# Multi-layer decoder with differential, sparse, memory and stick-breaking attention blocks

A Trainium2 kernel in raw Bass, and a series of changes to it. Each change is traced through the code, then its result is given.

One program runs feed-forward layers, projections and several kinds of attention on 512 tokens, with matmul operands split into a rounded high part (`XH`, `WH`) and a remainder (`XL`, `WL`). Softmax attention goes through quads of four members: PE writes scores into banks 0 to 3, the vector engine takes maxima, the scalar engine exponentiates, PE transposes into banks 4 and 5, and `values` accumulates in banks 6 and 7 until `take` copies the bank out. Stick-breaking attention walks `SBSTEPS`: `sb_scores` fills one of six banks, `sb_round` puts a step's log term into one of eight slots of `XH`, `sb_tail` adds the terms of the same head's steps, `sb_weights` exponentiates, and `sb_values` accumulates. PE runs `sb_tail` four steps and `sb_values` six steps behind `sb_scores`. Counting semaphores such as `exp_done`, `sb_tri`, `sb_a` and `sb_pv` order each write against the reads on the other engines.

## The inputs

The reference program's inputs, by name, type and shape:

~~~text
x: float32 [1, 512, 1024]
ff1_norm_pre: float32 [1, 1024]
ff1_w_gate: float32 [1, 1024, 2816]
ff1_w_up: float32 [1, 1024, 2816]
ff1_w_down: float32 [1, 2816, 1024]
ff1_norm_post: float32 [1, 1024]
mix_norm_pre: float32 [1, 1024]
w_in: float32 [1, 1024, 2840]
lambda_q1: float32 [1, 64]
lambda_k1: float32 [1, 64]
lambda_q2: float32 [1, 64]
lambda_k2: float32 [1, 64]
diff_subln: float32 [1, 128]
cmp_pe_k: float32 [1, 32, 64]
cmp_k_w1: float32 [1, 2048, 256]
cmp_k_w2: float32 [1, 256, 64]
cmp_pe_v: float32 [1, 32, 64]
cmp_v_w1: float32 [1, 2048, 256]
cmp_v_w2: float32 [1, 256, 64]
w_out: float32 [1, 1024, 1024]
mix_norm_post: float32 [1, 1024]
ff2_norm_pre: float32 [1, 1024]
ff2_w_gate: float32 [1, 1024, 2816]
ff2_w_up: float32 [1, 1024, 2816]
ff2_w_down: float32 [1, 2816, 1024]
ff2_norm_post: float32 [1, 1024]
mem_2: float32 [1, 256, 1024]
mix_norm_2: float32 [2, 1024]
a_in_2: float32 [1, 1024, 2560]
conv_w_2: float32 [1, 3, 768]
b_in_2: float32 [1, 1024, 1024]
kv_norm_2: float32 [1024]
w_kv_shared_2: float32 [1024, 1536]
w_mem_kv_2: float32 [2, 1024, 512]
w_o_2: float32 [2, 1024, 1024]
ffn_norm_2: float32 [2, 1024]
w_gate_2: float32 [2, 1024, 2816]
w_up_2: float32 [2, 1024, 2816]
w_down_2: float32 [2, 2816, 1024]
mem_norm_2: float32 [1024]
final_norm_2: float32 [1024]
~~~

## The kernel

This version passes the check below. Parts that the changes do not touch are left out, as marked.

~~~python
from contextlib import ExitStack
import numpy as np
import concourse.bass as bass
from concourse import mybir
P = 128
S = 512
NT = S // P
D = 1024
KC = D // P
FF = 2816
FC = FF // P
M = 256
DH = 64
EPS = 1e-6
NEG = -1e30
SPW = 40.0
NCMP = 31
NG = 2
LAMBDA_INIT = 0.2
QSCALE = DH ** -0.5
RING = 4
LOADS = RING // 2
PARTS = [("mem", 8), ("gu0", 2 * FC), ("down0", FC),
# ... lines 24 to 31 left out
NUNITS = _u
NLOAD = -(-NUNITS // RING) * RING
GAINS = ["mem", "ff1_pre", "ff1_post", "mix_pre", "mix_post", "ff2_pre", "ff2_post",
         "mixA", "ffnA", "kv", "mixB", "ffnB", "final"]
GCOL = {g: KC * i for i, g in enumerate(GAINS)}
C_SUB = KC * len(GAINS)
C_LAM = C_SUB + 1
C_PE = C_LAM + 4
C_W2 = C_PE + 32
C_CONV = C_W2 + 256
NSMALL = C_CONV + 18
K_ONE, K_NEG, K_TRI, K_ID, K_PERM, K_MASK, K_COS, K_SIN, K_ROW = 0, 128, 256, 384, 512, 640, 768, 1280, 1792
NCONST = K_ROW + 32
B_ID, B_CAUSAL, B_STRICT, B_CMP = 0, 128, 256, 384
NCONSTB = B_CMP + NT * 32
NORMS = [("mem", KC), ("ff1_pre", KC), ("ff1_post", KC), ("mix_pre", KC),
# ... lines 48 to 55 left out
PROJ = {
# ... lines 57 to 64 left out
TURNED = ("mv", "dv", "vs", "vw", "gl", "sv")
ROTARY = ("dk", "ks", "kw", "dq", "nq")
JOBS = {}
# ... lines 68 to 86 left out
TAKEN = {p: max(x["t"] for x in v if "t" in x) + 1 for p, v in JOBS.items()}
FLIPS = {x["f"]: x for v in JOBS.values() for x in v if "f" in x}
XN = {n: i for i, n in enumerate(
    ["mem", "ff1", "proj1", "out1", "ff2", "projA", "outA", "ffnA", "kv", "projB", "outB", "ffnB"])}
XU = {n: i for i, n in enumerate(["ff1", "mix1", "ff2", "mixA", "ffnA", "mixB", "ffnB"])}
def attention_quads(part):
    out = []
    if part == "mix1":
        for c in range(4):
            out.append(dict(kind="diff", half=0, blocks=NT, first=True, last=True, end=True,
                            members=[dict(chunk=c, tile=i, blocks=i + 1) for i in range(NT - 1, -1, -1)]))
        for i in TILE_ORDER:
            for g in range(NG):
                for b, kind in enumerate(("sel", "cmp", "win")):
                    nb = 1 if kind == "cmp" else i + 1
                    out.append(dict(kind=kind, half=g, blocks=nb, first=b == 0, last=b == 2,
                                    end=b == 2 and g == NG - 1,
                                    members=[dict(chunk=4 + r, tile=i, blocks=nb, gate=3 * (r + 4 * g) + BRANCH[kind])
                                             for r in range(4)]))
    else:
        for c in range(6, 8):
            for h in range(2):
                out.append(dict(kind="mem", half=h, blocks=M // P, first=True, last=True, end=h == 1,
                                members=[dict(chunk=c, tile=i, blocks=M // P) for i in range(NT)]))
    return out
BRANCH = {"cmp": 0, "sel": 1, "win": 2}
def items_after(qs, t, m):
    return [(x, b) for i, x in enumerate(qs) for b in range(x["blocks"])
            if 4 * (i + 1) + 4 * (b + 1) // x["blocks"] - 1 + SHIFT == 4 * t + m]
def number_quads():
    plans, s, q, e, o = {}, 0, 0, 0, 0
    for part in ("mix1", "mixA", "mixB"):
        plans[part] = attention_quads(part)
        for x in plans[part]:
            x["q"], x["e"], x["o"] = q, e, o
            for m, y in enumerate(x["members"]):
                y.update(kind=x["kind"], half=x["half"], p=4 * q + m, s=s, m=m,
                         n=NCMP if x["kind"] == "cmp" else y["blocks"] * P)
                s += 2 if x["kind"] == "diff" else 1
            q += 1
            e += x["blocks"]
            o += x["end"]
    return plans, s
TILE_ORDER = (3, 0, 2, 1)
ATT, NSTEP = number_quads()
QUADS = [x for part in ("mix1", "mixA", "mixB") for x in ATT[part]]
SUB_AT = 6
TILE_END = {t: n for n, t in enumerate(t for t, x in enumerate(ATT["mix1"]) if x["end"] and t >= 4)}
SHIFT = 1
LAG_P = 1
LAG_C = 2
HID_TURN = [("kw", 0), ("nq", 2)]
POOL_X_AT = 2
EARLY = 6
SIDE = {"mem": 1, "ff1": 1, "proj1": 2, "ff2": 2, "projA": 2, "ffnA": 2, "kv": 2, "ffnB": 2}
SSQ_AT = {"mem": 2, "ff1": 2, "proj1": 3, "ff2": 3, "projA": 3, "ffnA": 3, "kv": 3, "ffnB": 3}
LAG_T = 4
LAG_V = 6
SBANKS = 6
def program(nc, xT, memT, wstream, small, consts, constsb, out):
    F, R, BF = mybir.dt.float32, mybir.dt.float32r, mybir.dt.bfloat16
    ALU, ACT, AX = mybir.AluOpType, mybir.ActivationFunctionType, mybir.AxisListType
    ctx = ExitStack()
    with ctx:
        def sb(name, shape, dt=F):
            return ctx.enter_context(nc.sbuf_tensor(name, shape, dt))
        def sem(name):
            return ctx.enter_context(nc.semaphore(name))
        X = sb("X", [P, KC, S])
        XH = sb("XH", [P, KC, S], R)
        XL = sb("XL", [P, KC, S], R)
        W = sb("WORK", [P, FC, S])
        RAW = sb("RAW", [P, RING, D])
        WH = sb("WH", [P, RING, KC, P], R)
        WL = sb("WL", [P, RING, KC, P], R)
        HH = sb("HH", [P, 2, S], R)
        HL = sb("HL", [P, 2, S], R)
        RSTD = sb("RSTD", [P, S])
        LNV = sb("LNV", [P, S])
        SQ = sb("SQ", [P, 2, S])
        TMP = sb("TMP", [P, 2, S])
        Y0 = sb("Y0", [P, S])
        SUMS = sb("SUMS", [P, 2, P], R)
        ACC = sb("ACC", [P, S])
        PB = sb("PB", [P, 4, S])
        PT = sb("PT", [P, 2, S])
        CST = sb("CST", [P, NCONST])
        CSB = sb("CSB", [P, NCONSTB], BF)
        SM = sb("SM", [P, NSMALL])
        MK = sb("MK", [P, 2, 2, M])
        MV = sb("MV", [P, 2, 2, M])
        NMAX = sb("NMAX", [P, NSTEP])
        RSUM = sb("RSUM", [P, NSTEP])
        REC = sb("REC", [P, NSTEP])
        GATE = sb("GATE", [P, NT, 24])
        LAM = sb("LAM", [P, 8])
        HID = sb("HID", [P, 2, 2, 2 * NCMP])
        KCT = sb("KCT", [P, 32])
        VC = sb("VC", [32, P])
        EPSB = sb("EPSB", [P, 1])
        PS = ctx.enter_context(nc.psum_tensor("PS", [P, 8, S], F))
        Q = W
        V_DIFF = W[:, 14:18, :]
        V_SEL = W[:, 18, :].rearrange("p (t c) -> p t c", t=NT)
        V_WIN = W[:, 19, :].rearrange("p (t c) -> p t c", t=NT)
        V_SB = W[:, 14:20, :].rearrange("p a b -> p (a b)").rearrange("p (t c) -> p t c", t=NT)
        ASLOT = [PB[:, 2, :], PB[:, 3, :], W[:, 20, :], W[:, 21, :]]
        ESLOT = [PT[:, 0, :], PT[:, 1, :], TMP[:, 0, :], TMP[:, 1, :]]
        PSLOT = [PB[:, m, :] for m in range(4)] + [W[:, 20, :], W[:, 21, :], Y0[:, :], ACC[:, :]]
        Z = W[:, 16:20, :].rearrange("p a b -> p (a b)").rearrange("p (t c) -> p t c", t=2)[:, :, 0:S + 2]
        BH = HH[:, :, :].rearrange("p a b -> p (a b)")[:, 0:16 * 2 * NCMP].rearrange("p (l n) -> p l n", l=16)
        BL = HL[:, :, :].rearrange("p a b -> p (a b)")[:, 0:16 * 2 * NCMP].rearrange("p (l n) -> p l n", l=16)
        BT = PT[:, :, :].rearrange("p a b -> p (a b)")[:, 0:16 * 2 * NCMP]
        ONES, NEGS, TRI = CST[:, K_ONE:K_ONE + P], CST[:, K_NEG:K_NEG + P], CST[:, K_TRI:K_TRI + P]
        IDF, PERM = CST[:, K_ID:K_ID + P], CST[:, K_PERM:K_PERM + P]
        COS, SIN = CST[:, K_COS:K_COS + S], CST[:, K_SIN:K_SIN + S]
        CSB_IN = W[:, 8:10, :].rearrange("p a b -> p (a b)")[:, 0:NCONSTB]
        IDB = CSB[:, B_ID:B_ID + P]
        def split_x(stage, k, cols=S):
            if stage == "mem":
                c, r = 4 + k // 2, slice((k % 2) * M, (k % 2 + 1) * M)
                return XH[:, c, r], XL[:, c, r]
            return XH[:, k, 0:cols], XL[:, k, 0:cols]
        def gain(name, k):
            return SM[:, GCOL[name] + k:GCOL[name] + k + 1]
# ... lines 212 to 261 left out
        conv_done = sem("conv_done")
        sb_qk, sb_clip, sb_exp, sb_ln = sem("sb_qk"), sem("sb_clip"), sem("sb_exp"), sem("sb_ln")
        sb_l, sb_hi, sb_lo = sem("sb_l"), sem("sb_hi"), sem("sb_lo")
        sb_tri, sb_a, sb_pv, sb_o = sem("sb_tri"), sem("sb_a"), sem("sb_pv"), sem("sb_o")
        sums_ready = sem("sums_ready")
        out_ready, stored = sem("out_ready"), sem("stored")
        SBSTEPS = [(2 * c + r, j) for c in range(6) for j in range(NT - 1, -1, -1) for r in range(2)]
        def y_wait(eng, part, k):
            if part.startswith("out"):
                eng.wait_ge(unit_done, U0[part] + k + 1)
            elif k < KC - 1:
                eng.wait_ge(y_done, (KC - 1) * int(part[-1]) + k + 1)
            else:
                eng.wait_ge(unit_done, U0[part] + FC)
        def flip_wait(eng, f):
            eng.wait_ge(turned if FLIPS[f]["kind"] in TURNED else roped, FLIPS[f]["c"])
# ... lines 278 to 320 left out
            def update_x(part):
                for k in range(KC):
                    pool.wait_ge(y_scaled, KC * POSTS.index(part) + k + 1)
                    pool.tensor_tensor(X[:, k, :], X[:, k, :], TMP[:, k % 2, :],
                                       ALU.add).then_inc(x_ready, 1)
# ... lines 326 to 340 left out
        def _(act):
# ... lines 342 to 351 left out
            def unit(u, i=None):
                act.wait_ge(unit_done, u + 1 if i is None else i * RING + (u + 1))
            def tables():
                act.preload_act_table_set("natural_log_exp_and_others")
            def round_x(src, gain_name, ready, chunks=range(KC)):
                for k in chunks:
                    ready(k)
                    act.activation(split_x(gain_name, k)[0], src(k), ACT.Copy, scale=gain(gain_name, k)
                                   ).then_inc(xh_ready, 1)
            def squares(name, src, n, ready=None, cols=S):
                for k in range(n):
                    if ready:
                        ready(k)
                    if k >= 2:
                        act.wait_ge(sq_added, ADD0[name] + max(k - 2, 1))
                    act.activation(SQ[:, k % 2, 0:cols], src(k), ACT.Square).then_inc(sq_ready, 1)
            def rstd(name, n, bank, cols=S):
                act.wait_ge(ssq_done, NIDX[name] + 1)
                act.activation(LNV[:, 0:cols], PS[:, bank, 0:cols], ACT.Ln, bias=EPSB[:, 0:1],
                               scale=1.0 / (n * P)).then_inc(ln_done, 1)
                act.wait_ge(ln_done, NIDX[name] + 1)
                act.activation(RSTD[:, 0:cols], LNV[:, 0:cols], ACT.Exp, scale=-0.5).then_inc(rstd_ready, 1)
            def pre_norm(name, ready, before_last=None, chunks=range(KC)):
                def x(k):
                    return X[:, k, :]
                def wait(k):
                    if k == KC - 1 and before_last:
                        before_last()
                    ready(k)
# ... lines 381 to 395 left out
            def round_o(chunks, ready):
                for k in chunks:
                    ready(k)
                    act.activation(XH[:, k, :], W[:, k, :], ACT.Copy).then_inc(xh_ready, 1)
            def x_updated(stage):
                return lambda k: act.wait_ge(x_ready, KC * XU[stage] + k + 1)
            def xh_left(part, stage):
                def ready(k):
# ... lines 404 to 448 left out
            def refill(part, n, off=0):
                for u in range(U0[part] + off, U0[part] + off + n):
                    unit(u)
                    round_unit(u + RING)
            def attention(part):
                qs = ATT[part]
                def exps(y):
                    for j in range(2 if y["kind"] == "diff" else 1):
                        s, n, q = y["s"] + j, y["n"], y["p"] // 4
                        act.wait_ge(nmax_ready, s + 1)
                        if j:
                            dst = TMP[:, y["m"] % 2, 0:n]
                            if y["p"] >= 2:
                                act.wait_ge(p_ready, y["p"] - 1)
                        else:
                            dst = PSLOT[4 * (q % 2) + y["m"]][:, 0:n]
                            if q >= 2:
                                act.wait_ge(tr_done, QUADS[q - 2]["e"] + QUADS[q - 2]["blocks"])
                        act.activation(dst, PS[:, s % 4, 0:n], ACT.Exp, bias=NMAX[:, s:s + 1],
                                       accum_out=RSUM[:, s:s + 1]).then_inc(exp_done, 1)
                def store(x, b):
                    e = x["e"] + b
                    act.wait_ge(tr_done, e + 1)
                    if e >= 2:
                        act.wait_ge(pv_done, e - 1)
                    kp = NCMP if x["kind"] == "cmp" else P
                    c = b * P if x["kind"] == "diff" else 0
                    act.activation(PT[0:kp, e % 2, c:S], PS[0:kp, 4 + e % 2, c:S],
                                   ACT.Copy).then_inc(pt_ready, 1)
                for t in range(len(qs) + 2):
                    for m in range(4):
                        for x, b in items_after(qs, t, m):
                            store(x, b)
                        if t < len(qs):
                            exps(qs[t]["members"][m])
                    if part == "mix1" and t <= len(qs):
                        finish_heads(t)
            def split_tile(n):
                i = TILE_ORDER[n]
                act.wait_ge(o_taken, 4 + n + 1)
                act.activation(XH[:, 4:8, i * P:(i + 1) * P], W[:, 4:8, i * P:(i + 1) * P],
                               ACT.Copy).then_inc(xh_ready, 1)
            def finish_heads(t):
                h = t - SUB_AT
                if 0 <= h < 4:
                    act.wait_ge(o_taken, h + 1)
                    squares(f"sub{h}", lambda k: W[:, h, :], 1)
                if 0 <= h - 2 < 4:
                    act.wait_ge(sub_ready, h - 1)
                    act.activation(XH[:, h - 2, :], W[:, h - 2, :], ACT.Copy).then_inc(xh_ready, 1)
                if 0 <= h - 1 < 4:
                    rstd(f"sub{h - 1}", 1, 7)
                if t - 3 in TILE_END:
                    split_tile(TILE_END[t - 3])
# ... lines 503 to 520 left out
            def round_b(kv):
                act.wait_ge(b_tmp, 16 * (kv + 1))
                act.activation(HH[:, :, :].rearrange("p a b -> p (a b)")[:, 0:32 * NCMP], BT,
                               ACT.Copy).then_inc(b_hi, 1)
            def gelu(kv):
                act.wait_ge(hid_turned, kv + 1)
                src = PS[:, 7, 0:P].rearrange("p (h n) -> p h n", h=2)[:, :, 0:2 * NCMP]
                act.activation(HID[:, kv, :, :], src, ACT.Gelu_apprx_tanh).then_inc(hid_ready, 1)
            def raw_hidden():
                act.activation(Y0[0:2 * NCMP, 0:256], PS[0:2 * NCMP, 6, 0:256], ACT.Copy).then_inc(hid_raw, 1)
            def project(part):
                jobs = JOBS[part]
# ... lines 533 to 560 left out
            tables()
            def mem(k):
                return W[:, k // 2, (k % 2) * M:(k % 2 + 1) * M]
            round_unit(0)
# ... lines 565 to 585 left out
            act.wait_ge(cmp_done, 1)
            act.activation(KCT[:, 0:NCMP], PS[:, 6, 0:NCMP], ACT.Copy).then_inc(cmp_taken, 1)
            act.activation(VC[0:NCMP, :], PS[0:NCMP, 7, 0:P], ACT.Copy).then_inc(cmp_taken, 1)
            attention("mix1")
            split_tile(NT - 1)
# ... lines 591 to 611 left out
            def sb_exp_ln(t):
                e = ESLOT[t % 4][:, 0:S - SBSTEPS[t][1] * P]
                act.wait_ge(sb_clip, t + 1)
                act.activation(e, e, ACT.Exp).then_inc(sb_exp, 1)
                act.wait_ge(sb_exp, t + 1)
                act.activation(e, e, ACT.Ln, bias=1.0).then_inc(sb_ln, 1)
            def sb_round(t):
                w = S - SBSTEPS[t][1] * P
                act.wait_ge(sb_l, t + 1)
                if t >= 8:
                    act.wait_ge(sb_tri, t - 1)
                act.activation(XH[:, t % 8, 0:w], PB[:, t % 2, 0:w], ACT.Copy).then_inc(sb_hi, 1)
            def sb_weights(t):
                w = S - SBSTEPS[t][1] * P
                act.wait_ge(sb_tri, t + 1)
                if t >= 4:
                    act.wait_ge(sb_pv, t - 3)
                act.activation(ASLOT[t % 4][:, 0:w], PS[:, t % SBANKS, 0:w], ACT.Exp).then_inc(sb_a, 1)
            for t in range(n + LAG_T):
                if t >= LAG_T:
# ... lines 632 to 649 left out
        def _(pe):
            def three(o, wh, wl, xh, xl, start, stop):
                pe.matmul(o, wh, xh, start=start, stop=False)
                pe.matmul(o, wh, xl, start=False, stop=False)
                return pe.matmul(o, wl, xh, start=False, stop=stop)
            def have(u, i=None):
                pe.wait_ge(split_ready, u + 1 if i is None else i * RING + (u + 1))
            def features(u, bank, stage, cols=S, first=False, i=None):
                have(u, i)
                for k in range(KC):
                    if first:
                        pe.wait_ge(xn_ready, KC * XN[stage] + k + 1)
                    mm = three(PS[:, bank, 0:cols], WH[:, u % RING, k, :], WL[:, u % RING, k, :],
                               *split_x(stage, k, cols), k == 0, k == KC - 1)
                mm.then_inc(unit_done, 1)
            def side_by_side(units, stage, cols=S):
                for u, bank in units:
                    have(u)
                for k in range(KC):
                    pe.wait_ge(xn_ready, KC * XN[stage] + k + 1)
                    for u, bank in units:
                        mm = three(PS[:, bank, 0:cols], WH[:, u % RING, k, :], WL[:, u % RING, k, :],
                                   *split_x(stage, k, cols), k == 0, k == KC - 1)
                        if k == KC - 1:
                            mm.then_inc(unit_done, 1)
            def ssq(name, bank, cols=S):
                if name.startswith("sub"):
                    pe.wait_ge(sq_ready, SQ0[name] + 1)
                    src = SQ[:, 0, 0:cols]
                else:
                    pe.wait_ge(sq_added, ADD0[name] + KC - 1)
                    src = ACC[:, 0:cols]
                pe.matmul(PS[:, bank, 0:cols], ONES, src, start=True, stop=True).then_inc(ssq_done, 1)
            def gate_up(l, stage):
                u0 = U0[f"gu{l}"]
# ... lines 685 to 697 left out
            def down(l):
                u0 = U0[f"down{l}"]
                def step(k, order=range(KC), i=None):
# ... lines 701 to 704 left out
                    for c in order:
                        if k == 0 and c == 0:
                            pe.wait_ge(gu_free, FC * (l + 1))
                        mm = three(PS[:, c, :], WH[:, u % RING, c, :], WL[:, u % RING, c, :],
                                   HH[:, k % 2, :], HL[:, k % 2, :], k == 0, False)
                    mm.then_inc(unit_done, 1)
                step(0, (4, 5, 6, 7, 0, 1, 2, 3))
                step(1)
# ... lines 713 to 719 left out
                for c in range(KC + LAG_C):
                    for k, bank in ((FC - 2, c), (FC - 1, c - LAG_C)):
# ... lines 722 to 728 left out
                        if bank == KC - 1:
                            mm.then_inc(unit_done, 1)
                        elif k == FC - 1:
                            mm.then_inc(y_done, 1)
            def flip(x):
                f = x["f"]
                pe.wait_ge(taken, x["t"] + 1)
                if f >= 2:
                    flip_wait(pe, f - 2)
                if x["kind"] in ROTARY:
                    mm = pe.matmul(PS[:, 4 + f % 2, :], PERM, SQ[:, f % 2, :], start=True, stop=True)
                else:
                    for t in range(2 if x["kind"] == "mv" else NT):
                        mm = pe.transpose(PS[:, 4 + f % 2, t * P:(t + 1) * P], SQ[:, f % 2, t * P:(t + 1) * P], IDF)
                mm.then_inc(flipped, 1)
            def compress(x):
                kv, t, u = int(x["kind"] == "w1v"), x["j"], x["u"]
                have(u)
                if t == 0:
# ... lines 748 to 750 left out
                    else:
                        pe.wait_ge(rstd_ready, NIDX["mix_pre"] + 1)
                for n in range(4):
                    l = 4 * t + n
# ... lines 755 to 759 left out
                    mm = pe.matmul(o, BH[:, l, :], wl, start=False, stop=l == 15)
                mm.then_inc(unit_done, 1)
            def hidden_turned(kv):
                pe.wait_ge(hid_raw, kv + 1)
                for hc in range(2):
                    mm = pe.transpose(PS[:, 7, hc * DH:hc * DH + 2 * NCMP],
                                      Y0[0:2 * NCMP, hc * P:(hc + 1) * P], IDF[0:2 * NCMP, 0:2 * NCMP])
                mm.then_inc(hid_turned, 1)
            def project(part, stage, norm=None, cols=S):
                jobs = JOBS[part]
# ... lines 770 to 772 left out
                for i, x in enumerate(jobs):
# ... lines 774 to 784 left out
                    if i == SSQ_AT.get(stage, 1) - 1 and norm:
# ... lines 786 to 788 left out
                        if part == "mem":
                            pe.wait_ge(lam_prod, 1)
                            pe.matmul(PS[:, 6, 0:2], ONES, LAM[:, 0:2], start=True, stop=True).then_inc(lam_sum, 1)
                    if i >= 1 and "f" in jobs[i - 1]:
                        flip(jobs[i - 1])
                    if (x["kind"], x["j"]) in HID_TURN:
                        hidden_turned(HID_TURN.index((x["kind"], x["j"])))
                if "f" in jobs[-1]:
                    flip(jobs[-1])
            def scores(part, y):
                c, h, i = y["chunk"], y["half"], y["tile"]
                if part == "mix1" and y["s"] == 0:
                    pe.wait_ge(roped, 10)
                if y["p"] == 4 * 4:
                    pe.wait_ge(roped, 14)
                    pe.wait_ge(cmp_taken, 2)
                if y["kind"] == "diff":
                    pair_scores(y)
                    return
                for m in range(1):
                    s, n = y["s"] + m, y["n"]
                    if s >= 4:
                        pe.wait_ge(exp_done, s - 3)
                    half = m if y["kind"] == "diff" else h
                    r = slice(DH * half, DH * half + DH)
                    q = Q[r, c, i * P:(i + 1) * P]
                    if y["kind"] == "diff":
                        k = W[r, 8 + c, 0:n]
                    elif y["kind"] == "sel":
                        k = W[r, 12, 0:n]
                    elif y["kind"] == "win":
                        k = W[r, 13, 0:n]
                    elif y["kind"] == "cmp":
                        k = KCT[r, 0:n]
                    else:
                        k = MK[r, 0 if part == "mixA" else 1, c - 6, :]
                    masked = y["kind"] != "mem"
                    mm = pe.matmul(PS[:, s % 4, 0:n], q, k, start=True, stop=not masked)
                    if y["kind"] == "cmp":
                        mm = pe.matmul(PS[:, s % 4, 0:n], IDB, CSB[:, B_CMP + 32 * i:B_CMP + 32 * i + n],
                                       start=False, stop=True)
                    elif masked:
                        mm = pe.matmul(PS[:, s % 4, n - P:n], IDB, CSB[:, B_CAUSAL:B_CAUSAL + P],
                                       start=False, stop=True)
                    mm.then_inc(qk_done, 1)
            def pair_scores(y):
                c, i, n = y["chunk"], y["tile"], y["n"]
                if y["s"] >= 4:
                    pe.wait_ge(exp_done, y["s"] - 2)
                for m in range(2):
                    r = slice(DH * m, DH * m + DH)
                    pe.matmul(PS[:, (y["s"] + m) % 4, 0:n], Q[r, c, i * P:(i + 1) * P], W[r, 8 + c, 0:n],
                              start=True, stop=False)
                for m in range(2):
                    pe.matmul(PS[:, (y["s"] + m) % 4, n - P:n], IDB, CSB[:, B_CAUSAL:B_CAUSAL + P],
                              start=False, stop=True).then_inc(qk_done, 1)
            def transposes(x, b):
                e = x["e"] + b
                if e >= 2:
                    pe.wait_ge(pt_ready, e - 1)
                for y in x["members"]:
                    if b >= y["blocks"]:
                        continue
                    n = y["tile"] if x["kind"] == "diff" else y["m"]
                    if b == 0:
                        pe.wait_ge(p_ready, y["p"] + 1)
                    kp = NCMP if x["kind"] == "cmp" else P
                    src = PSLOT[4 * (x["q"] % 2) + y["m"]]
                    mm = pe.transpose(PS[0:kp, 4 + e % 2, n * P:(n + 1) * P], src[:, b * P:b * P + kp], IDF)
                mm.then_inc(tr_done, 1)
            def values(part, x, b):
                e, h = x["e"] + b, x["half"]
                c = x["members"][0]["chunk"]
                pe.wait_ge(pt_ready, e + 1)
                if x["first"] and h == 0 and b == 0 and x["o"] >= 2:
                    pe.wait_ge(o_taken, x["o"] - 1)
                if x["o"] == 5:
                    pe.wait_ge(ln_done, NIDX["sub3"] + 1)
                if x["o"] == 0:
                    pe.wait_ge(cmp_taken, 2)
                bank = 6 + x["o"] % 2
                kp = NCMP if x["kind"] == "cmp" else P
                f = slice(h * DH, (h + 1) * DH)
                o, n = PS[f, bank, :], 0
                if x["kind"] == "diff":
                    v, o, n = V_DIFF[:, b, c * P:(c + 1) * P], PS[:, bank, b * P:S], b * P
                elif x["kind"] == "cmp":
                    v = VC[0:NCMP, f]
                elif x["kind"] == "sel":
                    v = V_SEL[:, b, f]
                elif x["kind"] == "win":
                    v = V_WIN[:, b, f]
                else:
                    f = slice((c - 6) * P + h * DH, (c - 6) * P + (h + 1) * DH)
                    v = MV[:, 0 if part == "mixA" else 1, b, f]
                pe.matmul(o, v, PT[0:kp, e % 2, n:S], start=x["first"] and b == 0,
                          stop=x["last"] and b == x["blocks"] - 1, skip_group_check=True).then_inc(pv_done, 1)
            def attention(part):
                qs = ATT[part]
                late = []
                for t in range(len(qs) + 2):
                    for m in range(4):
                        if t < len(qs):
                            scores(part, qs[t]["members"][m])
                        items = items_after(qs, t, m)
                        if late and (len(late) == 2 or not items):
                            values(part, *late.pop(0))
                        for item in items:
                            if len(late) == 2:
                                values(part, *late.pop(0))
                            transposes(*item)
                            late.append(item)
                        if part == "mix1" and m == 2 and 1 <= t - SUB_AT <= 4:
                            h = t - SUB_AT - 1
                            pe.wait_ge(o_taken, 4)
                            if h:
                                pe.wait_ge(ln_done, NIDX["sub0"] + h)
                            ssq(f"sub{h}", 7)
            def output(part, stage, order=range(KC)):
                for j in range(KC):
                    u = U0[part] + j
                    have(u)
                    for n, k in enumerate(order):
                        if j == 0:
                            all8 = part == "out1" and k >= 4
                            pe.wait_ge(xn_ready, KC * XN[stage] + (KC if all8 else n + 1))
                        mm = three(PS[:, j, :], WH[:, u % RING, k, :], WL[:, u % RING, k, :],
                                   XH[:, k, :], XL[:, k, :], n == 0, n == KC - 1)
                        if part != "out1" and j == KC - 1 and k < KC - 1:
                            mm.then_inc(xh_used, 1)
                    mm.then_inc(unit_done, 1)
            project("mem", "mem", "mem", M)
            pe.wait_ge(taken, TAKEN["mem"])
            gate_up(0, "ff1")
            down(0)
# ... lines 924 to 932 left out
            for g in range(NG):
                n = slice(g * NCMP, (g + 1) * NCMP)
                for hc in range(2):
                    mm = pe.matmul(PS[0:NCMP, 7, g * DH:(g + 1) * DH], HID[:, 1, hc, n], w2[:, 1, hc, :],
                                   start=hc == 0, stop=hc == 1)
            mm.then_inc(cmp_done, 1)
            pe.wait_ge(turned, FLIPS[JOBS["proj1"][8]["f"]]["c"])
            pe.wait_ge(masks_ready, 1)
# ... lines 941 to 954 left out
            pe.wait_ge(taken, TAKEN["projB"])
            pe.wait_ge(turned, FLIPS[max(FLIPS)]["c"])
            n = len(SBSTEPS)
            def sb_scores(t):
                h, j = SBSTEPS[t]
                if t >= SBANKS:
                    pe.wait_ge(sb_a, (t | 1) - SBANKS + 1)
                r = slice(DH * (h % 2), DH * (h % 2) + DH)
                pe.matmul(PS[:, t % SBANKS, 0:S - j * P], W[r, 8 + h // 2, j * P:(j + 1) * P],
                          Q[r, h // 2, j * P:S], start=True, stop=True).then_inc(sb_qk, 1)
            def sb_tail(t):
                h, j = SBSTEPS[t]
                w = S - j * P
                pe.wait_ge(sb_lo, t + 1)
                bank = PS[:, t % SBANKS, :]
                for n in range(NT - j):
                    col, width, m = n * P, w - n * P, SUMS[:, 1 if n == 0 else 0, :]
                    for part in (XH, XL):
                        pe.matmul(bank[:, col:w], m, part[:, (t - 2 * n) % 8, 0:width], start=False,
                                  stop=False, skip_group_check=True)
                pe.matmul(bank[:, 0:P], IDB, CSB[:, B_STRICT:B_STRICT + P], start=False, stop=True,
                          skip_group_check=True).then_inc(sb_tri, 1)
            def sb_values(t):
                h, j = SBSTEPS[t]
                c = h // 2
                w = S - j * P
                pe.wait_ge(sb_a, t + 1)
                if h % 2 == 0 and j == NT - 1 and c >= 2:
                    pe.wait_ge(sb_o, c - 1)
                r = slice(DH * (h % 2), DH * (h % 2) + DH)
                pe.matmul(PS[r, 6 + c % 2, j * P:S], V_SB[:, j, h * DH:(h + 1) * DH], ASLOT[t % 4][:, 0:w],
                          start=j == NT - 1, stop=j == 0, skip_group_check=True).then_inc(sb_pv, 1)
            pe.wait_ge(sums_ready, 1)
            for t in range(0, n + LAG_V, 2):
                if t < n:
                    sb_scores(t)
                    sb_scores(t + 1)
                if 0 <= t - LAG_T < n:
                    sb_tail(t - LAG_T)
                    sb_tail(t + 1 - LAG_T)
                if t >= LAG_V:
                    pe.wait_ge(sb_a, t - LAG_V + 2)
                    sb_values(t - LAG_V)
                    sb_values(t + 1 - LAG_V)
            pe.wait_ge(sb_o, 6)
            attention("mixB")
            output("outB", "outB")
            gate_up(3, "ffnB")
            down(3)
            ssq("final", 0)
        @block.vector
        def _(dve):
            chained = [0]
            def chain(ins):
                chained[0] += 1
                ins.then_inc(dve_chain, 1)
                dve.wait_ge(dve_chain, chained[0])
            def low(stage, name, k, src):
                dve.wait_ge(xh_ready, KC * XN[stage] + k + 1)
                hi, lo = split_x(stage, k)
                dve.scalar_tensor_tensor(lo, src, gain(name, k), hi.bitcast(F),
                                         ALU.mult, ALU.subtract).then_inc(xn_ready, 1)
# ... lines 1017 to 1023 left out
            def low_o(stage, chunks):
                for k in chunks:
                    dve.wait_ge(xh_ready, KC * XN[stage] + k + 1)
                    dve.tensor_tensor(XL[:, k, :], W[:, k, :], XH[:, k, :].bitcast(F),
                                      ALU.subtract).then_inc(xn_ready, 1)
            def gate_up(l):
                u0 = U0[f"gu{l}"]
                dve.wait_ge(rstd_ready, NIDX[PRE[l]] + 1)
                def step(f, i=None):
                    n, u = FC * l + f + 1, u0 + 2 * f + 1
# ... lines 1034 to 1053 left out
            def down(l):
                with dve.Fori(0, FC // 2 - 1) as i:
                    for s in range(2):
                        dve.wait_ge(hk_hi, i * 2 + (FC * l + s + 3))
                        dve.tensor_tensor(HL[:, s, :],
                                          W[:, bass.ds(i * 2 + (s + 2), 1), :].rearrange("p a b -> p (a b)"),
                                          HH[:, s, :].bitcast(F), ALU.subtract).then_inc(hk_ready, 1)
            def post(name, part, update, stage, nxt):
                y_wait(dve, part, 0)
                dve.tensor_copy(Y0[:, :], PS[:, 0, :]).then_inc(y0_done, 1)
                add_squares(name)
                dve.wait_ge(rstd_ready, NIDX[name] + 1)
                x0 = KC * XU[update]
                for k in range(KC + 2):
# ... lines 1068 to 1105 left out
            def low_b(kv):
                dve.wait_ge(b_hi, kv + 1)
                dve.tensor_tensor(HL[:, :, :].rearrange("p a b -> p (a b)")[:, 0:32 * NCMP], BT,
                                  HH[:, :, :].rearrange("p a b -> p (a b)")[:, 0:32 * NCMP].bitcast(F),
                                  ALU.subtract).then_inc(b_ready, 1)
# ... lines 1111 to 1130 left out
            def project(part, norm, cols=S):
                dve.wait_ge(rstd_ready, NIDX[norm] + 1)
                jobs = JOBS[part]
                rs = RSTD[:, 0:cols]
# ... lines 1135 to 1172 left out
            def attention(part):
                qs = ATT[part]
                members = [y for x in qs for y in x["members"]]
                def maximum(y):
                    for j in range(2 if y["kind"] == "diff" else 1):
                        s = y["s"] + j
                        dve.wait_ge(qk_done, s + 1)
                        dve.tensor_reduce(NMAX[:, s:s + 1], PS[:, s % 4, 0:y["n"]], AX.X, ALU.max,
                                          negate=True).then_inc(nmax_ready, 1)
                def scale(y):
                    s, n = y["s"], y["n"]
                    p = PSLOT[4 * (y["p"] // 4 % 2) + y["m"]][:, 0:n]
                    if y["kind"] == "diff":
                        dve.wait_ge(exp_done, s + 2)
                        chain(dve.reciprocal(REC[:, s:s + 2], RSUM[:, s:s + 2]))
                        p1 = TMP[:, y["m"] % 2, 0:n]
                        chain(dve.tensor_scalar(p1, p1, REC[:, s + 1:s + 2], LAM[:, 6:7], ALU.mult, ALU.mult))
                        dve.scalar_tensor_tensor(p, p, REC[:, s:s + 1], p1, ALU.mult,
                                                 ALU.add).then_inc(p_ready, 1)
                        return
                    dve.wait_ge(exp_done, s + 1)
                    chain(dve.reciprocal(REC[:, s:s + 1], RSUM[:, s:s + 1]))
                    if y["kind"] == "mem":
                        dve.tensor_scalar(p, p, REC[:, s:s + 1], None, ALU.mult).then_inc(p_ready, 1)
                    else:
                        dve.tensor_scalar(p, p, REC[:, s:s + 1], GATE[:, y["tile"], y["gate"]:y["gate"] + 1],
                                          ALU.mult, ALU.mult).then_inc(p_ready, 1)
                def take(x):
                    dve.wait_ge(pv_done, x["e"] + x["blocks"])
                    bank = PS[:, 6 + x["o"] % 2, :]
                    y = x["members"][0]
                    if x["kind"] in ("diff", "mem"):
                        dst = W[:, y["chunk"], :]
                    else:
                        dst = W[:, 4:8, y["tile"] * P:(y["tile"] + 1) * P]
                        bank = bank.rearrange("p (c s) -> p c s", c=4)
                    dve.tensor_copy(dst, bank).then_inc(o_taken, 1)
                for i in range(len(members) + 8):
                    if i < len(members):
                        maximum(members[i])
                    if 0 <= i - LAG_P < len(members):
                        scale(members[i - LAG_P])
                    t = i // 4
                    if i % 4 == 1 and part == "mix1":
                        finish_heads(t)
                    if i % 4 == 3 and t >= 2 and qs[t - 2]["end"]:
                        take(qs[t - 2])
            def low_tile(n):
                i = TILE_ORDER[n]
                dve.wait_ge(xh_ready, KC * XN["out1"] + 4 + n + 1)
                dve.tensor_tensor(XL[:, 4:8, i * P:(i + 1) * P], W[:, 4:8, i * P:(i + 1) * P],
                                  XH[:, 4:8, i * P:(i + 1) * P].bitcast(F), ALU.subtract).then_inc(xn_ready, 1)
            def finish_heads(t):
# ... lines 1226 to 1229 left out
                if 0 <= h < 4:
                    dve.wait_ge(rstd_ready, NIDX[f"sub{h}"] + 1)
                    chain(dve.scalar_tensor_tensor(W[:, h, :], W[:, h, :], SM[:, C_SUB:C_SUB + 1], RSTD[:, :],
                                                   ALU.mult, ALU.mult))
# ... lines 1234 to 1241 left out
            for name in ("ff1_post", "ff2_post"):
                g = SM[:, GCOL[name]:GCOL[name] + KC]
                chain(dve.tensor_scalar(g, g, 0.5, None, ALU.mult))
            def mem(k):
                return W[:, k // 2, (k % 2) * M:(k % 2 + 1) * M]
            for k in range(KC):
                low("mem", "mem", k, mem(k))
            add_squares("mem", M)
            dve.wait_ge(consts_in, 32)
            dve.tensor_copy(CSB[:, :], CSB_IN).then_inc(masks_ready, 1)
            dve.wait_ge(masks_ready, 1)
            dve.wait_ge(lam_exp, 1)
# ... lines 1254 to 1288 left out
            def sb_take(c):
                dve.wait_ge(sb_pv, 8 * (c + 1))
                dve.tensor_copy(W[:, c, :], PS[:, 6 + c % 2, :]).then_inc(sb_o, 1)
# ... lines 1292 to 1320 left out
            add_y("down3", None, "final")
            dve.wait_ge(rstd_ready, NIDX["final"] + 1)
            for k in range(KC):
                dve.scalar_tensor_tensor(W[:, k, :], X[:, k, :], gain("final", k), RSTD[:, :],
                                         ALU.mult, ALU.mult).then_inc(out_ready, 1)
PRE = ["ff1_pre", "ff2_pre", "ffnA", "ffnB"]
POSTS = ["down0", "out1", "down1"]
def column_units(w):
    n = w.shape[1] // P
    return w.reshape(KC, P, n, P).transpose(2, 1, 0, 3)
def row_units(w):
    return w.reshape(w.shape[0] // P, P, KC, P)
def gate_up_units(g, u):
    return np.stack([column_units(g), column_units(u)], axis=1).reshape(2 * FC, P, KC, P)
def compress_units(w):
    return w.reshape(4, 4, P, 2, P).transpose(0, 2, 1, 3, 4).reshape(4, P, 8, P)
def per_feature(g):
    return g.reshape(-1, P).T
# ... lines 1339 to 1367 left out
def kernel(**inputs):
# ... lines 1369 to 1398 left out
    stream = stream.reshape(NLOAD // 2, 2, P, D).transpose(0, 2, 1, 3).reshape(NLOAD // 2, P, 2 * D)
    def col(v):
        return np.concatenate([v, np.zeros(P - v.shape[0], np.float32)])[:, None]
    gains = {"mem": a["mem_norm_2"], "ff1_pre": a["ff1_norm_pre"][0], "ff1_post": a["ff1_norm_post"][0],
# ... lines 1403 to 1420 left out
    args = [nc.dram_tensor(k, v.shape, mybir.dt.from_np(v.dtype), kind="ExternalInput").ap()
            for k, v in arrays.items()]
    args.append(nc.dram_tensor("outT", (P, KC, S), mybir.dt.float32, kind="ExternalOutput").ap())
# ... lines 1424 to 1428 left out
~~~

## The check

Each version is built for the chip and then run in the instruction-level simulator with its race detector on. The run must end, and the outputs must be finite and agree with the reference within bounds. A version can fail by a data race (a PSUM bank conflict among them), a semaphore race, a deadlock, NaN or inf, wrong values, a read of memory that it has not written, or a refusal by the build. The simulator fills memory that was never written with NaN and refuses most reads of bytes that still belong to an earlier tile.

## Change 1, to the kernel above

~~~diff
--- before.py
+++ after.py
@@ -96,18 +96,20 @@
             out.append(dict(kind="diff", half=0, blocks=NT, first=True, last=True, end=True,
                             members=[dict(chunk=c, tile=i, blocks=i + 1) for i in range(NT - 1, -1, -1)]))
         for i in TILE_ORDER:
-            for g in range(NG):
+            for half in range(2):
                 for b, kind in enumerate(("sel", "cmp", "win")):
                     nb = 1 if kind == "cmp" else i + 1
-                    out.append(dict(kind=kind, half=g, blocks=nb, first=b == 0, last=b == 2,
-                                    end=b == 2 and g == NG - 1,
-                                    members=[dict(chunk=4 + r, tile=i, blocks=nb, gate=3 * (r + 4 * g) + BRANCH[kind])
-                                             for r in range(4)]))
+                    out.append(dict(kind=kind, half=half, blocks=nb, first=b == 0, last=b == 2,
+                                    end=b == 2 and half == 1,
+                                    members=[dict(chunk=4 + r, tile=i, blocks=nb, side=g,
+                                                  gate=3 * (r + 4 * g) + BRANCH[kind])
+                                             for r in (2 * half, 2 * half + 1) for g in range(NG)]))
     else:
         for c in range(6, 8):
-            for h in range(2):
-                out.append(dict(kind="mem", half=h, blocks=M // P, first=True, last=True, end=h == 1,
-                                members=[dict(chunk=c, tile=i, blocks=M // P) for i in range(NT)]))
+            for half in range(2):
+                out.append(dict(kind="mem", half=half, blocks=M // P, first=True, last=True, end=half == 1,
+                                members=[dict(chunk=c, tile=i, blocks=M // P, side=h)
+                                         for i in (2 * half, 2 * half + 1) for h in range(2)]))
     return out
 BRANCH = {"cmp": 0, "sel": 1, "win": 2}
 def items_after(qs, t, m):
@@ -120,7 +122,7 @@
         for x in plans[part]:
             x["q"], x["e"], x["o"] = q, e, o
             for m, y in enumerate(x["members"]):
-                y.update(kind=x["kind"], half=x["half"], p=4 * q + m, s=s, m=m,
+                y.update(kind=x["kind"], p=4 * q + m, s=s, m=m,
                          n=NCMP if x["kind"] == "cmp" else y["blocks"] * P)
                 s += 2 if x["kind"] == "diff" else 1
             q += 1
@@ -492,6 +494,8 @@
                 h = t - SUB_AT
                 if 0 <= h < 4:
                     act.wait_ge(o_taken, h + 1)
+                    if h:
+                        act.wait_ge(ssq_done, NIDX[f"sub{h - 1}"] + 1)
                     squares(f"sub{h}", lambda k: W[:, h, :], 1)
                 if 0 <= h - 2 < 4:
                     act.wait_ge(sub_ready, h - 1)
@@ -796,7 +800,6 @@
                 if "f" in jobs[-1]:
                     flip(jobs[-1])
             def scores(part, y):
-                c, h, i = y["chunk"], y["half"], y["tile"]
                 if part == "mix1" and y["s"] == 0:
                     pe.wait_ge(roped, 10)
                 if y["p"] == 4 * 4:
@@ -804,31 +807,34 @@
                     pe.wait_ge(cmp_taken, 2)
                 if y["kind"] == "diff":
                     pair_scores(y)
-                    return
-                for m in range(1):
-                    s, n = y["s"] + m, y["n"]
-                    if s >= 4:
-                        pe.wait_ge(exp_done, s - 3)
-                    half = m if y["kind"] == "diff" else h
-                    r = slice(DH * half, DH * half + DH)
-                    q = Q[r, c, i * P:(i + 1) * P]
-                    if y["kind"] == "diff":
-                        k = W[r, 8 + c, 0:n]
-                    elif y["kind"] == "sel":
+            def two_scores(part, ys):
+                kind, n, s = ys[0]["kind"], ys[0]["n"], ys[0]["s"]
+                if s >= 4:
+                    pe.wait_ge(exp_done, s - 2)
+                for y in ys:
+                    c, i = y["chunk"], y["tile"]
+                    r = slice(DH * y["side"], DH * y["side"] + DH)
+                    if kind == "sel":
                         k = W[r, 12, 0:n]
-                    elif y["kind"] == "win":
+                    elif kind == "win":
                         k = W[r, 13, 0:n]
-                    elif y["kind"] == "cmp":
+                    elif kind == "cmp":
                         k = KCT[r, 0:n]
                     else:
                         k = MK[r, 0 if part == "mixA" else 1, c - 6, :]
-                    masked = y["kind"] != "mem"
-                    mm = pe.matmul(PS[:, s % 4, 0:n], q, k, start=True, stop=not masked)
-                    if y["kind"] == "cmp":
-                        mm = pe.matmul(PS[:, s % 4, 0:n], IDB, CSB[:, B_CMP + 32 * i:B_CMP + 32 * i + n],
+                    mm = pe.matmul(PS[:, y["s"] % 4, 0:n], Q[r, c, i * P:(i + 1) * P], k, start=True,
+                                   stop=kind == "mem")
+                    if kind == "mem":
+                        mm.then_inc(qk_done, 1)
+                if kind == "mem":
+                    return
+                for y in ys:
+                    i = y["tile"]
+                    if kind == "cmp":
+                        mm = pe.matmul(PS[:, y["s"] % 4, 0:n], IDB, CSB[:, B_CMP + 32 * i:B_CMP + 32 * i + n],
                                        start=False, stop=True)
-                    elif masked:
-                        mm = pe.matmul(PS[:, s % 4, n - P:n], IDB, CSB[:, B_CAUSAL:B_CAUSAL + P],
+                    else:
+                        mm = pe.matmul(PS[:, y["s"] % 4, n - P:n], IDB, CSB[:, B_CAUSAL:B_CAUSAL + P],
                                        start=False, stop=True)
                     mm.then_inc(qk_done, 1)
             def pair_scores(y):
@@ -849,7 +855,7 @@
                 for y in x["members"]:
                     if b >= y["blocks"]:
                         continue
-                    n = y["tile"] if x["kind"] == "diff" else y["m"]
+                    n = y["tile"] if x["kind"] == "diff" else 2 * y["side"] + y["m"] // 2
                     if b == 0:
                         pe.wait_ge(p_ready, y["p"] + 1)
                     kp = NCMP if x["kind"] == "cmp" else P
@@ -890,6 +896,8 @@
                     for m in range(4):
                         if t < len(qs):
                             scores(part, qs[t]["members"][m])
+                            if qs[t]["kind"] != "diff" and m % 2 == 0:
+                                two_scores(part, qs[t]["members"][m:m + 2])
                         items = items_after(qs, t, m)
                         if late and (len(late) == 2 or not items):
                             values(part, *late.pop(0))
~~~

The change regroups the quads of `attention_quads` other than `diff` so that each holds both head sides of two tiles or chunks, issues scores in pairs through `two_scores`, and remaps `transposes` columns. Two things are to be checked: whether `values` multiplies each column group of `PT` by the V half of its members' side, and whether the `exp_done` wait in `two_scores` frees both `PS` banks it overwrites.

Members 0 to 3 of the `half` 0 quad are chunk 4 side 0, chunk 4 side 1, chunk 5 side 0 and chunk 5 side 1. `transposes` places them at blocks `2 * y["side"] + y["m"] // 2`, which are 0, 2, 1, 3. Columns 0:256 of `PT` therefore belong to side 0 and columns 256:512 to side 1. `values` still sets `h` to `x["half"]`, takes one slice `f`, and writes `PS[f, bank, :]` from all 512 columns. For `half` 0 both sides meet `V_SEL[:, b, f]` with `f` 0:64, and side 1 lands in partitions 0:64 at blocks 2 and 3, which `take` copies into chunks 6 and 7. The `half` 1 quads and the `mem` quads mix sides in the same manner.

In `two_scores`, `exp_done` at `s - 2` counts the exponentials of steps 0 to s-3. Steps s-4 and s-3 were the last users of banks `s % 4` and `(s + 1) % 4`, and each exponential follows its `nmax_ready`, so both banks are free.

Every count is met and all data stay finite, but side 1 of each `half` 0 branch quad is multiplied by side 0's V and stored under the wrong chunk, so the outputs disagree with the reference.

Verdict: it gives wrong values.

Result: the version gave wrong values.

~~~text
output 0 (1, 512, 1024): relative error 5.437e-01 (under 2e-2 is asked for); farthest at (0, 42, 229): 26.26407241821289 for -6.717401504516602
~~~

## Change 2, to the kernel above

~~~diff
--- before.py
+++ after.py
@@ -265,7 +265,7 @@
         sb_tri, sb_a, sb_pv, sb_o = sem("sb_tri"), sem("sb_a"), sem("sb_pv"), sem("sb_o")
         sums_ready = sem("sums_ready")
         out_ready, stored = sem("out_ready"), sem("stored")
-        SBSTEPS = [(2 * c + r, j) for c in range(6) for j in range(NT - 1, -1, -1) for r in range(2)]
+        SBSTEPS = [(h, j) for h in range(12) for j in range(NT - 1, -1, -1)]
         def y_wait(eng, part, k):
             if part.startswith("out"):
                 eng.wait_ge(unit_done, U0[part] + k + 1)
@@ -619,7 +619,7 @@
                 w = S - SBSTEPS[t][1] * P
                 act.wait_ge(sb_l, t + 1)
                 if t >= 8:
-                    act.wait_ge(sb_tri, t - 1)
+                    act.wait_ge(sb_tri, t - 4)
                 act.activation(XH[:, t % 8, 0:w], PB[:, t % 2, 0:w], ACT.Copy).then_inc(sb_hi, 1)
             def sb_weights(t):
                 w = S - SBSTEPS[t][1] * P
@@ -802,10 +802,7 @@
                 if y["p"] == 4 * 4:
                     pe.wait_ge(roped, 14)
                     pe.wait_ge(cmp_taken, 2)
-                if y["kind"] == "diff":
-                    pair_scores(y)
-                    return
-                for m in range(1):
+                for m in range(2 if y["kind"] == "diff" else 1):
                     s, n = y["s"] + m, y["n"]
                     if s >= 4:
                         pe.wait_ge(exp_done, s - 3)
@@ -831,17 +828,6 @@
                         mm = pe.matmul(PS[:, s % 4, n - P:n], IDB, CSB[:, B_CAUSAL:B_CAUSAL + P],
                                        start=False, stop=True)
                     mm.then_inc(qk_done, 1)
-            def pair_scores(y):
-                c, i, n = y["chunk"], y["tile"], y["n"]
-                if y["s"] >= 4:
-                    pe.wait_ge(exp_done, y["s"] - 2)
-                for m in range(2):
-                    r = slice(DH * m, DH * m + DH)
-                    pe.matmul(PS[:, (y["s"] + m) % 4, 0:n], Q[r, c, i * P:(i + 1) * P], W[r, 8 + c, 0:n],
-                              start=True, stop=False)
-                for m in range(2):
-                    pe.matmul(PS[:, (y["s"] + m) % 4, n - P:n], IDB, CSB[:, B_CAUSAL:B_CAUSAL + P],
-                              start=False, stop=True).then_inc(qk_done, 1)
             def transposes(x, b):
                 e = x["e"] + b
                 if e >= 2:
@@ -958,7 +944,7 @@
             def sb_scores(t):
                 h, j = SBSTEPS[t]
                 if t >= SBANKS:
-                    pe.wait_ge(sb_a, (t | 1) - SBANKS + 1)
+                    pe.wait_ge(sb_a, t - SBANKS + 1)
                 r = slice(DH * (h % 2), DH * (h % 2) + DH)
                 pe.matmul(PS[:, t % SBANKS, 0:S - j * P], W[r, 8 + h // 2, j * P:(j + 1) * P],
                           Q[r, h // 2, j * P:S], start=True, stop=True).then_inc(sb_qk, 1)
@@ -970,7 +956,7 @@
                 for n in range(NT - j):
                     col, width, m = n * P, w - n * P, SUMS[:, 1 if n == 0 else 0, :]
                     for part in (XH, XL):
-                        pe.matmul(bank[:, col:w], m, part[:, (t - 2 * n) % 8, 0:width], start=False,
+                        pe.matmul(bank[:, col:w], m, part[:, (t - n) % 8, 0:width], start=False,
                                   stop=False, skip_group_check=True)
                 pe.matmul(bank[:, 0:P], IDB, CSB[:, B_STRICT:B_STRICT + P], start=False, stop=True,
                           skip_group_check=True).then_inc(sb_tri, 1)
@@ -985,17 +971,13 @@
                 pe.matmul(PS[r, 6 + c % 2, j * P:S], V_SB[:, j, h * DH:(h + 1) * DH], ASLOT[t % 4][:, 0:w],
                           start=j == NT - 1, stop=j == 0, skip_group_check=True).then_inc(sb_pv, 1)
             pe.wait_ge(sums_ready, 1)
-            for t in range(0, n + LAG_V, 2):
+            for t in range(n + LAG_V):
                 if t < n:
                     sb_scores(t)
-                    sb_scores(t + 1)
                 if 0 <= t - LAG_T < n:
                     sb_tail(t - LAG_T)
-                    sb_tail(t + 1 - LAG_T)
                 if t >= LAG_V:
-                    pe.wait_ge(sb_a, t - LAG_V + 2)
                     sb_values(t - LAG_V)
-                    sb_values(t + 1 - LAG_V)
             pe.wait_ge(sb_o, 6)
             attention("mixB")
             output("outB", "outB")
~~~

The change orders `SBSTEPS` head by head, runs the PE loop over them one step at a time with matching indices and waits, and folds `pair_scores` into `scores`. Two things are to be checked: whether `sb_tri` at `t - 4` covers every `sb_tail` that reads the `XH` slot `sb_round` overwrites, and whether `sb_tail` at `(t - n) % 8` reads only its own head's steps.

With `SBSTEPS` head by head, t is 4h + 3 - j. A step is read by its own head's tails only, the last being the one with j = 0, at t + j. `sb_round(t)` overwrites the term of step t-8, whose last reader is no later than `sb_tail(t - 5)`. `sb_tri` at `t - 4` counts tails 0 to t-5, and the Trainium skill ("TensorE: Matmul & The Clock Gate") states that matmuls complete in program order, so all their reads are over. That tail is issued in iteration t-1 and needs nothing of step t.

`sb_tail(t)` takes n from 0 to 3 - j, so `(t - n) % 8` names steps t back to t - 3 + j, and that last one is (h, 3). The width `w - n * P` equals the 512 - (j + n) * 128 columns that `sb_round` wrote for step t-n.

In the folded `scores`, bank `s % 4` was last read for step s-4, and `exp_done` at `s - 3` counts its exponential, which itself follows `nmax_ready`. `sb_scores` at `t - SBANKS + 1` counts `sb_weights(t - 6)`, the last reader of its bank. `sb_values(t)` itself waits for `sb_a` at t+1, so it does not need the loop wait that is dropped.

Verdict: it passes the check.

Result: the version passed the check.

## Change 3, to the kernel above

~~~diff
--- before.py
+++ after.py
@@ -619,7 +619,7 @@
                 w = S - SBSTEPS[t][1] * P
                 act.wait_ge(sb_l, t + 1)
                 if t >= 8:
-                    act.wait_ge(sb_tri, t - 1)
+                    act.wait_ge(sb_tri, t - 4)
                 act.activation(XH[:, t % 8, 0:w], PB[:, t % 2, 0:w], ACT.Copy).then_inc(sb_hi, 1)
             def sb_weights(t):
                 w = S - SBSTEPS[t][1] * P
~~~

The change lowers the `sb_tri` count that `sb_round` waits for, from `t - 1` to `t - 4`, before it overwrites a slot of `XH`. Two things are to be checked: whether every `sb_tail` that reads step `t - 8` through `(t - 2 * n) % 8` is complete at that count, and whether the `XL` slot of the same step is rewritten only after its last read.

`SBSTEPS` alternates two heads, so steps 0, 2, 4 and 6 are (0, 3), (0, 2), (0, 1) and (0, 0). `sb_tail(6)` has four trips, and at n = 3 it reads slot (6 - 6) % 8 = 0, width 512 - 384 = 128, into columns 384:512 of bank 0. Slot 0 holds step 0, so step 0's last reader is `sb_tail(6)`, six steps after it was rounded.

`sb_round(8)` writes slot 8 % 8 = 0. Step 8 is (2, 3), so it writes columns 0:128, exactly those bytes. Its `sb_tri` count is now 4, which covers tails 0 to 3. Its other wait, `sb_l` at 9, concerns step 8, whose scores PE issues in iteration 8, while `sb_tail(6)` is issued in iteration 10 behind `sb_scores(11)`. Neither wait puts the write behind that read.

The `XL` slot has the same last reader, the following matmul of `sb_tail(6)`; the `XH` write already breaks. The scalar engine overwrites `XH` slot 0 unordered against PE's read of it, so head 0 can sum head 2's term.

Verdict: it fails with a data race.

Result: the version failed with a data race.

~~~text
RaceCondition: Single-core race (core 0)
WRITE(XH) without proper synchronization with prior op READ(XH) which is PE instruction #7698, but this WRITE is only synchronized with PE instructions through #7687.
Prior Instruction I-8376 :  PE Matmult out=[dt.float32@PS_set+384:[[4096, 128], [1, 128]]] in=[dt.float32r@XH_set:[[4096, 128], [1, 128]], dt.float32r@SUMS_set:[[256, 128], [1, 128]]] start_tensor_calc=False stop_tensor_calc=False tile_size=(128, 128) tile_position=(0, 0) 
Current Instruction I-2380 : ACT Activation wait:S[sb_tri]>=4 out=[dt.float32r@XH_set:[[4096, 128], [1, 128]]] in=[dt.float32@PB_set:[[2048, 128], [1, 128]], 0, 1, 0] func=ActivationFunctionType.Copy  update:S[sb_hi]++1
~~~
